# A change to a kernel

A Trainium2 kernel in raw Bass. Each change is traced through the code before it is run; then its result is given, and at the end why.

## The inputs

From the reference program:

~~~python
D_MODEL = 1024
BATCH = 1
SEQ = 512
DEPTH = 1
D_CONV = 1024
CONV_WIDTH = 31
RWKV_HEAD = 64
RWKV_HEADS = D_MODEL // RWKV_HEAD
D_RWKV = RWKV_HEADS * RWKV_HEAD
DECAY_LORA = 64
AAA_LORA = 64
TS_WIDTH = 3 * D_RWKV + DECAY_LORA + AAA_LORA
SPLITS = (D_CONV, 2 * D_CONV, 3 * D_CONV, 3 * D_CONV + TS_WIDTH, 3 * D_CONV + TS_WIDTH + D_RWKV, 3 * D_CONV + TS_WIDTH + D_RWKV + D_MODEL)
D_IN = 3 * D_CONV + TS_WIDTH + D_RWKV + 2 * D_MODEL
RWKV_SPLITS = (D_RWKV, 2 * D_RWKV, 3 * D_RWKV, 3 * D_RWKV + DECAY_LORA)
RMS_EPS = 1e-6
LN_EPS = 1e-5
GN_EPS = 64e-5
L2_EPS = 1e-12
DEPTH_2 = 2
CHUNK = 64
N_META = 16
Q_BLOCK = 128
N_A = max(1, DEPTH_2 // 2)
N_B = DEPTH_2 - N_A
N_HEADS = 8
A_HEAD_DIM = D_MODEL // N_HEADS
A_KV_HEADS = 2
IDX_HEADS = 8
IDX_DIM = 64
TOPK_MAX = 256
A_Q = N_HEADS * A_HEAD_DIM
A_KV = A_KV_HEADS * A_HEAD_DIM
A_IDXQ = IDX_HEADS * IDX_DIM
A_IN = A_Q + 2 * A_KV + A_IDXQ + IDX_DIM + IDX_HEADS
B_HEAD_DIM = D_MODEL // (2 * N_HEADS)
def setup_inputs(seed=0):
    out = dict(first_inputs(seed))
    for name, value in second_inputs(seed + 1).items():
        if name != "x":
            out[name + "_2"] = value
    return out
def setup_inputs(seed=0):
    import zlib
    import numpy as np
    out = dict(_drawn_inputs(seed))
    spreads = {}
    factors = {'ada_b': 3.27,
     'conv_b': 7.898,
     'conv_ln_b': 8.0,
     'rwkv_w2': 7.831,
     'rwkv_a0': 3.773,
     'rwkv_gn_b': 7.48,
     'qn_a_2': 5.697,
     'kn_a_2': 5.196,
     'lam_q1_2': 4.857,
     'lam_k1_2': 4.694,
     'lam_q2_2': 6.633,
     'conv_b_2': 4.414,
     'kn_b_2': 3.287,
     'qn_b_2': 3.739,
     'subln_b_2': 2.695}
    for name, (base, spread) in spreads.items():
        noise = np.random.default_rng([zlib.crc32(name.encode()), seed]).standard_normal(out[name].shape)
        drawn = base * np.exp(spread * noise) if base else spread * noise
        out[name] = __import__('jax').numpy.asarray(drawn.astype(out[name].dtype))
    for name, factor in factors.items():
        out[name] = (out[name] * factor).astype(out[name].dtype)
    return out
~~~

## The kernel

This version passes the check below. Parts that the changes do not touch are left out, as marked.

~~~python
from contextlib import ExitStack
from itertools import chain
import math
import numpy as np
import concourse.bass as bass
from concourse import mybir
F32 = mybir.dt.float32
F32R = mybir.dt.float32r
ALU = mybir.AluOpType
ACT = mybir.ActivationFunctionType
P = 128
S = 512
T = 528
HT = 264
# ... lines 15 to 18 left out
LOW = -3.0e38
LAM_INIT = 0.8 - 0.6 * math.exp(-0.3)
NRAW, NSPL = 5, 3
ON_POOL = ("w_in", "a_in", "out", "a_out", "b_out", "conv_out")
BEFORE = "pffftpfffftpfffffpfffffpftffffff"
# ... lines 24 to 29 stand in the diff
    for name, n in [("c", 8), ("ada_b", 24), ("norm_g", 8), ("conv_k", 31 * 8), ("conv_b", 8),
# ... lines 31 to 41 left out
CI, CONE, CBLK, CPAIR, CLEV = 0, 128, 256, 384, 512
CEYE2 = CLEV + 6 * 64
CSCAN = CEYE2 + 64
CEPS = CSCAN + 512
NC = CEPS + 8
EPS = (1e-6, 1e-5, 64e-5)
# ... lines 48 to 55 left out
def plan_units():
    units = []
# ... lines 58 to 86 left out
    for j in range(8):
# ... lines 88 to 99 stand in the diff
        for j in range(8):
            for k0, nk in ((0, 8), (8, 8), (16, 6)):
                units.append((f"down{layer}", j * P, k0, nk))
    return units
SIGNALS = {
# ... lines 105 to 130 left out
    "dve_out": "y mm conv_add conv_sum mean conv_centred conv_sq conv_normed conv_gated y2 gated mixed m x2",
# ... lines 132 to 138 stand in the diff
    "lo_pool": "lo_pool",
# ... lines 140 to 156 left out
    def at(self, step, *key):
        assert not self.known or (step, *key) in self.value, (step, key)
        return self.sems[SIGNAL_OF[step]], self.value.get((step, *key), 1)
class Waits:
    def __init__(self, engine):
        self.engine, self.seen = engine, {}
    def wait_ge(self, sem, value):
        if self.seen.get(id(sem), 0) < value:
            self.seen[id(sem)] = value
            self.engine.wait_ge(sem, value)
# ... lines 167 to 169 left out
def build(nc, wall, xT, vecs, consts, onehot, relt, lora, metaT, outT, gdram, odram):
    ctx = ExitStack()
    with ctx:
        tally = Tally(lambda name: ctx.enter_context(nc.semaphore("s_" + name)))
        up, at = tally.up, tally.at
# ... lines 175 to 179 left out
        def grid(t, k):
            return t.rearrange("p (k n) -> p k n", k=k)
        PS = ctx.enter_context(nc.psum_tensor("PS", [P, 8, 512], F32))
# ... lines 183 to 196 left out
        con = keep("con", NC)
# ... lines 198 to 201 left out
        def col(name, j=0):
            return vec[:, VEC[name] + j:VEC[name] + j + 1]
        def cst(first, n=128, parts=P):
            return con[0:parts, first:first + n]
        epscol = {x: con[:, CEPS + n:CEPS + n + 1] for n, x in enumerate(EPS)}
        ident, ones, blk = cst(CI), cst(CONE), cst(CBLK)
# ... lines 208 to 214 left out
        sq0 = grid(sb("sq", z1 + 16384, 2 * S), 2)
        acc0 = sb("acc", z1 + 20480, S)
# ... lines 217 to 240 left out
        AM, PQ = parts(tmp("AM", 1024)), parts(tmp("PQ", 1024))
# ... lines 242 to 256 left out
        rowsof = [slice(0, 64), slice(64, 128)]
# ... lines 258 to 275 left out
        HOFF = room - base - 8 * T * 4
        H = grid(sb("H", HOFF, 8 * T), 8)
# ... lines 278 to 283 left out
        NOFF = HOFF - 2 * 8 * T * 4
        m = [top]
        def blockmem(name, cols, dt=F32, parts=P):
            t = sb(name, m[0], cols, dt, parts)
            m[0] += (cols * 4 + 31) // 32 * 32
            assert m[0] <= NOFF, name
            return t
        nhi, nlo = grid(sb("nhi", NOFF, 8 * T, F32R), 8), grid(sb("nlo", NOFF + 8 * T * 4, 8 * T, F32R), 8)
        sq = grid(blockmem("sq3", 2 * T), 2)
        acc, rstd = blockmem("acc3", 536), blockmem("rstd3", 536)
# ... lines 294 to 305 left out
        vT = blockmem("vT", T)
        Vk = grid(blockmem("Vk", 5 * 256), 5)
# ... lines 308 to 311 left out
        PTa = [grid(blockmem("PT", 5 * P), 5)]
        stt_a = blockmem("stt", 64)
# ... lines 314 to 320 stand in the diff
        for layer in range(2):
# ... lines 322 to 327 left out
        olo_b = grid(sb("olo_b", m[0], 8 * T, F32R), 8)
        kB = grid(blockmem("kB", 8 * T), 8)
        Vb = grid(blockmem("Vb", 5 * 1024), 5)
        ohi_b = grid(sb("ohi_b", m[0], 8 * T, F32R), 8)
        qB = grid(blockmem("qB", 8 * T), 8)
        Lb = grid(blockmem("Lb", 6 * T), 6)
# ... lines 334 to 339 stand in the diff
            if n <= 512:
                return [(PS[:, b, 0:n], 0, n)]
            return [(PS[:, b, 0:HT], 0, HT), (PS[:, b + 1, 0:HT], HT, HT)]
        def psv(n, b):
            return PS[:, b, 0:n] if n <= 512 else PS[:, b:b + 2, 0:HT]
        def sv(ap, n):
            return ap if n <= 512 else ap.rearrange("p (a n) -> p a n", a=2)
        def rows_of(i):
            return (0, 16, 16) if i == 4 else (16 + P * i, P, WIDTH[i])
        def tz(h, i):
            return TZ[0:16, h, 400:416] if i == 4 else TZ[:, h, T - WIDTH[i]:T]
        units = plan_units()
        NU = len(units)
        offs, slot, LO = [], [], []
        n = s = 0
        for what, _, _, nk in units:
# ... lines 356 to 363 left out
        banks = {}
# ... lines 365 to 370 left out
        class Count:
            def __init__(self):
                self.next, self.done = 0, 0
            def take(self):
                while units[self.next][0] == "ada":
                    self.next += 1
                self.next += 1
                return self.next - 1
            def ahead(self, upto):
                was, self.done = self.done, max(self.done, min(upto, NU))
                return range(was, self.done)
        def run(order, **parts):
            for name in order:
                next(parts[name], None)
# ... lines 385 to 390 stand in the diff
        def turned_by(name, n):
            return (("b_PT_act" if name == "b" and n % 2 == 0 else name + "_PT"), n)
        def attention_steps():
            return [(h, i) for h in range(8) for i in (3, 2, 1, 0, 4)]
        def tensor(e):
            on = Waits(e)
            count = Count()
            def product(what, hi_, lo_, outs, rhs=None, start=True, stop=True, k0=0, order=None):
                i = count.take()
                assert units[i][0] == what, (i, units[i], what)
                nk, cuts = units[i][3], (whi[slot[i]], wlo[slot[i]])
                on.wait_ge(*at("hi", i))
                for k in range(nk):
                    if k:
# ... lines 405 to 411 stand in the diff
                        for n, (out, lo, w) in enumerate(outs):
                            q = e.matmul(out, cuts[a][:, k * P:(k + 1) * P], (hi_, lo_)[b][:, kr, lo:lo + w],
                                         start=start and k == 0 and a == b == 0, stop=stop and k == nk - 1 and a == 1)
                    if k == nk - 1:
                        q.then_inc(*up("unit", i))
# ... lines 417 to 501 left out
                def turn(name, src, *then):
                    b = bank((name, j), *then)
                    for t in range(4):
                        q = e.transpose(PS[:, b, t * P:(t + 1) * P], src(t), ident)
                    q.then_inc(*up("turned", name, j))
# ... lines 507 to 682 left out
            def bank_free(b, *then):
                for step in free2[b]:
                    on.wait_ge(*at(*step))
                free2[b] = then
            later = []
            def flush():
                while later:
                    later.pop(0)()
            def sums(src, n, b, mat):
                for out, lo, w in halves(n, b):
                    q = e.matmul(out, mat, src[:, lo:lo + w], start=True, stop=True)
                return q
# ... lines 695 to 733 left out
            def select():
                on.wait_ge(*at("ki"))
                for i in range(4):
# ... lines 737 to 746 left out
                        yield
# ... lines 748 to 757 stand in the diff
                normed("a_in", ("ka_raw", k), beside=sel)
                head_norm("ka", k, ones)
            for k in range(2):
# ... lines 761 to 767 stand in the diff
            for _ in sel:
                pass
            def attention(name, maps, qk, values, head, PT, Ls):
                flush()
                steps = attention_steps()
# ... lines 773 to 836 left out
            def qk_a(h, s, n):
                if n % 5 == 0:
# ... lines 839 to 851 stand in the diff
                for j in range(22):
                    for n in range(2):
                        normed(f"up{layer}", ("U", layer, j, n), (lambda k: on.wait_ge(*at(rhs, k))) if j == n == 0 else None)
                residual(f"down{layer}", f"ffn{layer}", fhi[layer], flo[layer], f"f{layer}", 3, last=layer == 1)
            residual("a_out", "res_a", ohi_a, olo_a, "oa")
            ffn(0, "res_a_n")
# ... lines 858 to 896 stand in the diff
        def scalar(e):
            on = Waits(e)
            count = Count()
# ... lines 900 to 904 left out
            def act(out, src, func, **kw):
                if func in (ACT.Ln, ACT.Exp):
                    log_exp()
                elif func in (ACT.Sigmoid, ACT.Silu, ACT.Tanh):
                    table[0] = func
                return e.activation(out, src, func, **kw)
# ... lines 911 to 919 left out
            def passed():
                ahead(count.take() + 3)
# ... lines 922 to 925 left out
            def power(dst, n, b, scale, eps, log, rsqrt):
                log_exp()
                act(sv(dst[:, 0:n], n), psv(n, b), ACT.Ln, scale=scale, bias=epscol[eps]).then_inc(*up(*log))
                on.wait_ge(*at(*log))
                act(dst[:, 0:n], dst[:, 0:n], ACT.Exp, scale=-0.5).then_inc(*up(*rsqrt))
# ... lines 931 to 1135 left out
            def flush():
                while later:
                    later.pop(0)()
            def normed(beside=None):
                if beside:
                    for _ in range(7):
                        next(beside, None)
                passed()
                flush()
# ... lines 1145 to 1171 left out
            act(kiT[64:128, :], kiT[0:64, :], ACT.Copy).then_inc(*up("ki"))
# ... lines 1173 to 1175 left out
            act(wtok[:, :, :], grid(PS[:, 4, 0:32], 4), ACT.Copy).then_inc(*up("wtok"))
            def select():
                for i in range(4):
                    q0, nq, w = rows_of(i)
                    for h in range(8):
# ... lines 1181 to 1183 left out
                        act(sv(rel[:, h % 2, 0:w], w), psv(w, (4, 6)[h % 2]), ACT.Relu, scale=0.125).then_inc(*up("rel", i, h))
                        yield
# ... lines 1186 to 1201 stand in the diff
            a_last = count.next - 1
            for _ in sel:
                pass
            def attention(name, maps, head, PT, Ls, st_, dst, dst_free):
                flush()
                steps = attention_steps()
                ring = 3 if maps == 2 else 2
                parts = []
                def cells(n, s):
                    c0 = 8 * (n % 3) + 4 * s
                    nq = rows_of(steps[n][1])[1]
                    return [st_[0:nq, c0 + k:c0 + k + 1] for k in range(3)]
# ... lines 1214 to 1268 left out
            attention("a", 1, head_a, PTa, La, stt_a, oTa, lambda h: on.wait_ge(*at("oa", h)))
            def residual(what, name, gname, gj, n_units, last=False):
                for j in range(8):
# ... lines 1272 to 1276 left out
                    if j == 0:
                        on.wait_ge(*at("unit", what))
                    act(nhi[:, j, :], H[:, j, :], ACT.Copy, scale=col(gname, gj + j)).then_inc(*up(name + "_hi", j))
                    if j >= 2:
                        on.wait_ge(*at(name + "_squares", j - 2))
# ... lines 1282 to 1288 stand in the diff
                        w0 = VEC["conv_w_2"] + layer * 132 + n * 22 + j
# ... lines 1290 to 1293 left out
                        act(V2[n], U0[layer][n][:, 0:T], ACT.Identity, scale=vec[:, w0:w0 + 1],
                            bias=vec[:, bc:bc + 1]).then_inc(*up("tap0", layer, j, n))
                    on.wait_ge(*at("taps", layer, j, 0))
                    act(V2[0], V2[0], ACT.Silu).then_inc(*up("f_silu", layer, j))
# ... lines 1298 to 1343 stand in the diff
            assert count.next == NU
        def vector(e):
            on = Waits(e)
            count = Count()
# ... lines 1348 to 1371 left out
            def passed():
                ahead(count.take() + 3)
                return count.next - 1
# ... lines 1375 to 1669 left out
            def operand_lo(k, gcol, name):
                e.scalar_tensor_tensor(nlo[:, k, :], H[:, k, :], gcol, nhi[:, k, :].bitcast(F32), ALU.mult,
                                       ALU.subtract).then_inc(*up(name, k))
# ... lines 1673 to 1689 left out
            def flush():
                while later:
                    later.pop(0)()
            turn2 = [0]
            def a_pair():
                turn2[0] += 1
                return 2 * ((turn2[0] - 1) % 2)
# ... lines 1697 to 1704 left out
            def evac(dst, b, i, *name):
                on.wait_ge(*at("unit", i))
                e.tensor_tensor(sv(dst, T), psv(T, b), sv(rstd[:, 0:T], T), ALU.mult).then_inc(*up(*name))
# ... lines 1708 to 1805 left out
                def cells(n, s):
                    c0 = 8 * (n % 3) + 4 * s
                    nq = rows_of(steps[n][1])[1]
                    return [st_[0:nq, c0 + k:c0 + k + 1] for k in range(3)]
# ... lines 1810 to 1868 left out
            def bias_a(n, h, i):
                if i == 4:
                    return tz(h, i)
                on.wait_ge(*at("bias", n))
                return MB[n % 2][:, 0:WIDTH[i]]
            def head_a(h, n):
                yield
                on.wait_ge(*at("oa_hi", h))
# ... lines 1877 to 1883 stand in the diff
                    operand_lo(j, col(gname, gj + j), name + "_n")
                    on.wait_ge(*at(name + "_sq", j))
                    accumulate(j, sq[:, j % 2, :], acc[:, 0:T], name + "_squares")
                for j in range(8):
# ... lines 1888 to 1891 left out
                        rest(j - 1)
# ... lines 1893 to 1902 stand in the diff
# ... lines 1903 to 1909 left out
                        e.scalar_tensor_tensor(V2[n], U0[layer][n][:, 1:1 + T], vec[:, w0 + 44:w0 + 45], V2[n], ALU.mult,
                                               ALU.add).then_inc(*up("tap1", layer, j, n))
                        on.wait_ge(*at("tap1", layer, j, n))
                        e.scalar_tensor_tensor(V2[n], U0[layer][n][:, 2:2 + T], vec[:, w0 + 88:w0 + 89], V2[n], ALU.mult,
                                               ALU.add).then_inc(*up("taps", layer, j, n))
# ... lines 1915 to 1917 left out
# ... lines 1918 to 1973 stand in the diff
        def gpsimd(e):
            on = Waits(e)
            count = Count()
            def ahead(upto):
                for i in count.ahead(upto):
                    if units[i][0] != "ada" and LO[i] == "lo_pool":
                        w = slice(0, units[i][3] * P)
                        on.wait_ge(*at("hi", i))
                        e.tensor_tensor(wlo[slot[i]][:, w], raw[i % NRAW][:, w], whi[slot[i]][:, w].bitcast(F32),
                                        ALU.subtract).then_inc(*up("lo_pool", i))
            def passed():
                ahead(count.take() + 3)
# ... lines 1986 to 2082 left out
            def normed(beside=None):
                if beside:
                    for _ in range(7):
                        next(beside, None)
                passed()
                next(scaling, None)
# ... lines 2089 to 2101 left out
                e.tensor_tensor(MB[n % 2][:, 0:w], tz(h, i), mask[i][:, :], ALU.add).then_inc(*up("bias", n))
# ... lines 2103 to 2197 left out
    for what, c0, k0, nk in plan_units():
# ... lines 2199 to 2212 left out
    lam = np.zeros((P, 4), np.float32)
# ... lines 2214 to 2235 left out
~~~

## The check

Each version is built for the chip and then run in the instruction-level simulator with its race detector on. The run must end, and the outputs must be finite and agree with the reference within bounds. A version can fail by a data race, a semaphore race, a deadlock, NaN or inf, wrong values, a read of memory that it has not written, or a refusal by the build. The simulator fills memory that was never written with NaN and refuses most reads of bytes that still belong to an earlier tile.

## Change 1, to the kernel above

~~~diff
--- before.py
+++ after.py
@@ -24,6 +24,8 @@
 PERIOD = ("c" "sc" "sc" "sc" "sc" "s" "fftftftftftff" "cscpsc" "t" "cpsc" "cpsc" "tt" "csc" "tt" "cccps" "ffffftfff"
           "c" "fpffftftftff" "cc" "ftftftftffff")
 SLOT = 1024
+BESIDE = "agagagagg" "agagagag" "agagagag" "aagaag" "aaaag"
+AFTER = "ag" * 10
 VEC = {}
 def _columns():
     at = 0
@@ -88,12 +90,14 @@
         units.append(("a_out", j * P, 0, 8))
     for layer in range(2):
         if layer:
-            for j in range(16):
-                units.append(("b_kv", j * P, 0, 8))
             for j in (0, 4, 1, 5, 2, 6, 3, 7):
                 units.append(("b_q", j * P, 0, 8))
-            for j in range(8):
-                units.append(("b_out", j * P, 0, 8))
+            for p in range(4):
+                for j in (p, 4 + p, 8 + 2 * p, 9 + 2 * p):
+                    units.append(("b_kv", j * P, 0, 8))
+            for k0 in (0, 4):
+                for j in range(8):
+                    units.append(("b_out", j * P, k0, 4))
         for j in range(22):
             units.append((f"up{layer}", j * P, 0, 8))
             units.append((f"up{layer}", 2816 + j * P, 0, 8))
@@ -132,7 +136,7 @@
     "dve_norm": "n0 x3_squares stats_0 stats_1 stats_meta",
     "dve_a": "ki_raw wi qi score ka_raw round above equal ranks picked ka va qa_raw qa",
     "dve_a_maps": "a_max a_neg a_inv a_PT a_PT_end oa",
-    "dve_rows": "res_a res_a_n res_a_squares ffn0 ffn0_n ffn0_squares res_b res_b_n res_b_squares ffn1 n2",
+    "dve_rows": "res_a res_a_n res_a_squares ffn0 ffn0_n ffn0_squares res_b1 res_b res_b_n res_b_squares ffn1 n2",
     "dve_ffn": "U_zero U tap1 taps f_gated f0 f1",
     "dve_b": "lam_pr lam_diff lam kb_raw kb vb qb_raw qb",
     "dve_b_maps": "b_max b_neg b_inv b_lam b_weights b_PT b_PT_end ob_f ob",
@@ -314,7 +318,7 @@
         ohi_a = grid(sb("ohi_a", m[0], 8 * T, F32R), 8)
         qall = grid(blockmem("qall", 8 * T), 8)
         PTa.append(grid(blockmem("PT2", 5 * P), 5))
-        sqh, oTa = acc, sq
+        sqh, oTa, vTb = acc, sq, sq
         gq, gsub = small[:, 56:58], small[:, 58:59]
         onecol = con[:, CONE:CONE + 1]
         fhi, flo, U0 = [], [], []
@@ -334,6 +338,7 @@
         PTb = [grid(blockmem("PTb", 5 * P), 5)]
         oTb = grid(blockmem("oT", 3 * T), 3)
         PTb.append(grid(blockmem("PTb2", 5 * P), 5))
+        sqb = blockmem("sqb", 536)
         stt_b, lam = small[:, 16:48], small[:, 48:56]
         place = [0, 4, 1, 5, 2, 6, 3, 7]
         def halves(n, b):
@@ -385,6 +390,12 @@
             for name in "cspft":
                 for _ in parts[name]:
                     pass
+        def run_beside(attend, made):
+            for name in "g" * 32 + 8 * BESIDE + AFTER:
+                next(attend if name == "a" else made, None)
+            for part in (attend, made):
+                for _ in part:
+                    pass
         shifts = [unit for j in range(-2, 9) for unit in fills(j) if unit[0] in ("low", "mix")]
         def nothing():
             return iter(())
@@ -405,7 +416,7 @@
                         yield
                     if rhs:
                         rhs(k0 + k)
-                    kr = order[k] if order else k0 + k
+                    kr = order[k0 + k] if order else k0 + k
                     for a, b in ((0, 0), (0, 1), (1, 0)):
                         if a and not k:
                             on.wait_ge(*at(LO[i], i))
@@ -748,10 +759,10 @@
                     for _ in range((3 if w == 144 else 16) + 2):
                         yield
             sel = select()
-            def turn_v(src, t_free):
+            def turn_v(src, b):
                 for c in range(5):
                     n = P if c < 4 else 16
-                    bb, c0 = (4, c * P) if c < 4 else (5, 0)
+                    bb, c0 = (b, c * P) if c < 4 else (b + 1, 0)
                     q = e.transpose(PS[0:n, bb, c0:c0 + P], src[:, c * P:c * P + n], ident)
                 return q
             for k in range(2):
@@ -761,7 +772,7 @@
                 normed("a_in", ("va", k), beside=sel)
                 on.wait_ge(*at("va", k))
                 bank_free(4, ("Vk", k))
-                turn_v(vT, None).then_inc(*up("va_turned", k))
+                turn_v(vT, 4).then_inc(*up("va_turned", k))
             for h in range(8):
                 normed("a_in", ("qa_raw", h), beside=sel)
                 head_norm("qa", h, ones)
@@ -839,13 +850,13 @@
                     on.wait_ge(*at("qa", h))
                 return slice(0, P), qall[:, h, :], kT[:, h // 4, :]
             attention("a", 1, qk_a, lambda h, c, m_: Vk[0:m_, c, (h // 4) * P:(h // 4 + 1) * P], lambda h: nothing(), PTa, La)
-            def residual(what, name, hi_, lo_, rhs, n_units=1, order=None, last=False):
+            def residual(what, name, hi_, lo_, rhs, n_units=1, order=None, last=False, first=0):
                 for j in range(8):
                     b = pair_of_banks((name, j))
                     for c in range(n_units):
                         full(what, hi_, lo_, [(PS[:, b, 0:S], 16, S)] if last else halves(T, b),
                              (lambda k: on.wait_ge(*at(rhs, k))) if j == 0 else None,
-                             start=(c == 0), stop=(c == n_units - 1), k0=8 * c, order=order)
+                             start=(c == 0), stop=(c == n_units - 1), k0=first + 8 * c, order=order)
                 if not last:
                     norm_end(name)
             def ffn(layer, rhs):
@@ -858,39 +869,108 @@
             on.wait_ge(*at("lam_pr"))
             bank_free(4, ("lam_exp",))
             e.matmul(PS[:, 4, 0:2], con[0:64, CONE:CONE + 128], lam[0:64, 0:2], start=True, stop=True).then_inc(*up("lam_sum"))
-            for k in range(8):
-                normed("b_kv", ("kb_raw", k), (lambda k: on.wait_ge(*at("ffn0_n", k))) if k == 0 else None)
-                head_norm("kb", k, blk)
-            for k in range(8):
-                normed("b_kv", ("vb", k))
-                def turn_vb(k=k):
-                    on.wait_ge(*at("vb", k))
-                    bank_free(4, ("Vb", k))
-                    turn_v(qB[:, 6 + k % 2, :], None).then_inc(*up("vb_turned", k))
-                later.append(turn_vb)
             for h in (0, 2, 4, 6):
                 for kt in (h // 2, 4 + h // 2):
-                    normed("b_q", ("qb_raw", kt), (lambda k: on.wait_ge(*at("n2", k))) if (h, kt) == (0, 0) else None)
+                    normed("b_q", ("qb_raw", kt), (lambda k: on.wait_ge(*at("ffn0_n", k))) if (h, kt) == (0, 0) else None)
                     head_norm("qb", kt, blk)
-            def qk_b(h, s, n):
-                kt = 4 * s + h // 2
-                if n % 5 == 0:
-                    on.wait_ge(*at("qb", kt))
-                return rowsof[h % 2], qB[:, kt, :], kB[:, kt, :]
-            def head_b(h):
-                yield
-                on.wait_ge(*at("ob_sq", h))
-                for k in range(2):
-                    for step in free2[2 * k]:
+            def made_beside():
+                def steps_of(what, b, hi_, lo_, rhs=None, order=None):
+                    for k, _ in enumerate(product(what, hi_, lo_, halves(T, b), rhs, order=order)):
+                        if k == 3 or (k == 1 and what == "b_out"):
+                            flush()
+                        yield
+                for p in range(4):
+                    for k in (p, 4 + p):
+                        b = banks["kb", k] = pair_of_banks(("kb_log", k))
+                        yield from steps_of("b_kv", b, nhi, nlo, (lambda k: on.wait_ge(*at("n2", k))) if k == 0 else None)
+                        def norm_k(k=k, b=b):
+                            on.wait_ge(*at("kb_sq", k))
+                            sums(sqh, T, b, blk).then_inc(*up("kb_sum", k))
+                        later.append(norm_k)
+                        yield
+                    for k in (2 * p, 2 * p + 1):
+                        b = banks["vb", k] = pair_of_banks(("Vb", k))
+                        yield from steps_of("b_kv", b, nhi, nlo)
+                        def turn_vb(k=k, b=b):
+                            on.wait_ge(*at("vb", k))
+                            turn_v(vTb[:, k % 2, :], b).then_inc(*up("vb_turned", k))
+                        later.append(turn_vb)
+                        yield
+                for j in range(8):
+                    b = pair_of_banks(("res_b1", j))
+                    yield from steps_of("b_out", b, ohi_b, olo_b, (lambda k: on.wait_ge(*at("ob", k))) if j == 0 else None, place)
+                    yield
+            def attend():
+                steps = attention_steps()
+                N = len(steps)
+                free_s, free_t, free_o = {4: free2[4], 5: free2[4]}, [free2[6]], [free2[6]]
+                def scores_free(bb, *then):
+                    for b in bb:
+                        for step in free_s[b]:
+                            on.wait_ge(*at(*step))
+                        free_s[b] = then
+                def scores(n, s):
+                    h, i = steps[n]
+                    q0, nq, w = rows_of(i)
+                    rows, kt = rowsof[h % 2], 4 * s + h // 2
+                    if n % 5 == 0:
+                        on.wait_ge(*at("qb", kt))
+                        on.wait_ge(*at("kb", kt))
+                    scores_free((4, 5) if w > 512 else (4 + s,), ("b_max", n, s))
+                    for out, lo, m_ in halves(w, 4 if w > 512 else 4 + s):
+                        q = e.matmul(out[0:nq, :], qB[rows, kt, q0:q0 + nq], kB[rows, kt, lo:lo + m_], start=True, stop=True)
+                    q.then_inc(*up("b_scores", n, s))
+                def turn(n):
+                    h, i = steps[n]
+                    q0, nq, w = rows_of(i)
+                    L = Lb[:, 2 * (n % 3), :]
+                    whole, rem = w // P, w % P
+                    on.wait_ge(*at("b_weights", n))
+                    if whole:
+                        for step in free_t[0]:
+                            on.wait_ge(*at(*step))
+                        free_t[0] = [turned_by("b", n)]
+                        for c in range(whole):
+                            q = e.transpose(PS[:, 6, c * P:c * P + nq], L[0:nq, c * P:(c + 1) * P], con[0:nq, CI:CI + nq])
+                        q.then_inc(*up("b_turned", n, 0))
+                    for step in free_o[0]:
                         on.wait_ge(*at(*step))
-                    q = e.matmul(PS[:, 1 + 2 * k, 0:HT], ones, sqh[:, k * HT:(k + 1) * HT], start=True, stop=True)
-                q.then_inc(*up("ob_sum", h))
-                yield
-                for k in range(2):
-                    free2[2 * k] = [*free2[2 * k], ("ob_log", h)]
-                yield
-            attention("b", 2, qk_b, lambda h, c, m_: Vb[0:m_, c, h * P:(h + 1) * P], head_b, PTb, Lb)
-            residual("b_out", "res_b", ohi_b, olo_b, "ob", order=place)
+                    e.transpose(PS[0:rem, 7, 256:256 + nq], L[0:nq, whole * P:w],
+                                con[0:nq, CI:CI + nq]).then_inc(*up("b_turned", n, 1))
+                def apply(n):
+                    h, i = steps[n]
+                    q0, nq, w = rows_of(i)
+                    pt, nt = PTb[n % 2], (w + P - 1) // P
+                    on.wait_ge(*at("Vb", h))
+                    on.wait_ge(*at("b_PT_end", n))
+                    if w >= P:
+                        on.wait_ge(*at(*turned_by("b", n)))
+                    for c in range(nt):
+                        m_ = min(P, w - c * P)
+                        q = e.matmul(PS[:, 7, 0:nq], Vb[0:m_, c, h * P:(h + 1) * P], pt[0:m_, c, 0:nq], start=(c == 0), stop=(c == nt - 1))
+                    q.then_inc(*up("b_applied", n))
+                    free_o[0] = [("b_o", n)]
+                for n in range(N + 6):
+                    if n < N:
+                        scores(n, 0)
+                    yield
+                    if n < N:
+                        scores(n, 1)
+                    yield
+                    if 3 <= n <= N + 2:
+                        apply(n - 3)
+                    yield
+                    if 2 <= n <= N + 1:
+                        turn(n - 2)
+                    if n >= 8 and n % 5 == 3:
+                        h = n // 5 - 1
+                        on.wait_ge(*at("ob_sq", h))
+                        scores_free((4, 5), ("ob_log", h))
+                        sums(sqb, T, 4, ones).then_inc(*up("ob_sum", h))
+                    yield
+                free2[4], free2[6] = [*free_s[4], *free_s[5]], [*free_t[0], *free_o[0]]
+            run_beside(attend(), made_beside())
+            residual("b_out", "res_b", ohi_b, olo_b, "ob", order=place, first=4)
             ffn(1, "res_b_n")
             flush()
             assert count.next == NU
@@ -1186,16 +1266,16 @@
                     for _ in range((3 if w == 144 else 16) + 2):
                         yield
             sel = select()
-            def turned_v(dst, k):
-                act(dst[:, 0:4, k * P:(k + 1) * P], grid(PS[:, 4, :], 4), ACT.Copy)
-                return act(dst[0:16, 4, k * P:(k + 1) * P], PS[0:16, 5, 0:P], ACT.Copy)
+            def turned_v(dst, k, b):
+                act(dst[:, 0:4, k * P:(k + 1) * P], grid(PS[:, b, :], 4), ACT.Copy)
+                return act(dst[0:16, 4, k * P:(k + 1) * P], PS[0:16, b + 1, 0:P], ACT.Copy)
             for k in range(2):
                 normed(sel)
                 head_norm("ka", k, kT[:, k, :], 4, 1.0 / 128, ("ka", k - 1) if k else None)
             for k in range(2):
                 normed(sel)
                 on.wait_ge(*at("va_turned", k))
-                turned_v(Vk, k).then_inc(*up("Vk", k))
+                turned_v(Vk, k, 4).then_inc(*up("Vk", k))
             for h in range(8):
                 normed(sel)
                 head_norm("qa", h, qall[:, h, :], 4, 1.0 / 128, ("qa", h - 1) if h else ("ka", 1))
@@ -1282,7 +1362,7 @@
                     act(sq[:, j % 2, :], H[:, j, :], ACT.Square).then_inc(*up(name + "_sq", j))
                 if not last:
                     norm_end(name)
-            def ffn(layer, gname=None):
+            def ffn(layer, gname=None, gj=0):
                 for j in range(22):
                     for n in range(2):
                         normed()
@@ -1298,46 +1378,114 @@
                     on.wait_ge(*at("f_gated", layer, j))
                     act(fhi[layer][:, j, :], V2[1], ACT.Copy).then_inc(*up("f_hi", layer, j))
                 up_last = count.next - 1
-                residual(up_last, f"ffn{layer}", gname, 0, 3, last=gname is None)
+                residual(up_last, f"ffn{layer}", gname, gj, 3, last=gname is None)
             residual(a_last, "res_a", "ln_ffn_g_2", 0, 1)
-            ffn(0, "kv_norm_g_2")
+            ffn(0, "ln_attn_g_2", 8)
             on.wait_ge(*at("lam_sum"))
             act(lam[:, 2:4], PS[:, 4, 0:2], ACT.Exp).then_inc(*up("lam_exp"))
-            for k in range(8):
-                normed()
-                head_norm("kb", k, kB[:, k, :], 4, 1.0 / 64, ("kb", k - 1) if k else None)
-            for k in range(8):
-                normed()
-                def turn_vb(k=k):
-                    on.wait_ge(*at("vb_turned", k))
-                    turned_v(Vb, k).then_inc(*up("Vb", k))
-                later.append(turn_vb)
-            on.wait_ge(*at("unit", count.next - 1))
-            for k in range(8):
-                act(nhi[:, k, :], H[:, k, :], ACT.Copy, scale=col("ln_attn_g_2", 8 + k)).then_inc(*up("n2_hi", k))
-            was = ("kb", 7)
+            was = None
             for h in (0, 2, 4, 6):
                 for kt in (h // 2, 4 + h // 2):
                     normed()
                     head_norm("qb", kt, qB[:, kt, :], 4, 1.0 / 64, was)
                     was = ("qb", kt)
-            b_last = count.next - 1
-            def head_b(h, n):
-                on.wait_ge(*at("b_o", n))
-                on.wait_ge(*(at("ob_f", h - 1) if h else at(*was)))
-                act(sqh[:, 0:T], oTb[:, h % 3, :], ACT.Square).then_inc(*up("ob_sq", h))
-                yield
-                yield
-                on.wait_ge(*at("ob_sum", h))
-                act(sv(sqh[:, 0:T], T), PS[:, 1:4:2, 0:HT], ACT.Ln, scale=1.0 / 128, bias=epscol[1e-6]).then_inc(*up("ob_log", h))
-                on.wait_ge(*at("ob_log", h))
-                act(sqh[:, 0:T], sqh[:, 0:T], ACT.Exp, scale=-0.5).then_inc(*up("ob_rs", h))
-                yield
-                if h % 2:
-                    for h2 in (h - 1, h):
-                        on.wait_ge(*at("ob_f", h))
-                        act(ohi_b[:, place[h2], :], oTb[:, h2 % 3, :], ACT.Copy).then_inc(*up("ob_hi", h2))
-            attention("b", 2, head_b, PTb, Lb, stt_b, oTb, lambda h: on.wait_ge(*at("ob", h)))
+            on.wait_ge(*at("unit", count.next - 1))
+            for k in range(8):
+                act(nhi[:, k, :], H[:, k, :], ACT.Copy, scale=col("kv_norm_g_2", k)).then_inc(*up("n2_hi", k))
+            def made_beside():
+                prior = [was]
+                def steps_of(nk, at_step):
+                    for k in range(nk - 1):
+                        if k == at_step:
+                            flush()
+                        yield
+                    passed()
+                for p in range(4):
+                    for k in (p, 4 + p):
+                        yield from steps_of(8, 3)
+                        on.wait_ge(*at("kb_raw", k))
+                        on.wait_ge(*at(*prior[0]))
+                        act(sqh[:, 0:T], kB[:, k, :], ACT.Square).then_inc(*up("kb_sq", k))
+                        prior[0] = ("kb", k)
+                        def norm_k(k=k):
+                            on.wait_ge(*at("kb_sum", k))
+                            power(sqh, T, banks["kb", k], 1.0 / 64, 1e-6, ("kb_log", k), ("kb_rs", k))
+                        later.append(norm_k)
+                        yield
+                    for k in (2 * p, 2 * p + 1):
+                        yield from steps_of(8, 3)
+                        def turn_vb(k=k):
+                            on.wait_ge(*at("vb_turned", k))
+                            turned_v(Vb, k, banks["vb", k]).then_inc(*up("Vb", k))
+                        later.append(turn_vb)
+                        yield
+                for j in range(8):
+                    yield from steps_of(4, 1)
+                    yield
+            def attend():
+                steps = attention_steps()
+                N = len(steps)
+                def cell(n, s, k):
+                    nq, c = rows_of(steps[n][1])[1], 8 * (n % 3) + 4 * s + k
+                    return stt_b[0:nq, c:c + 1]
+                def scores(n):
+                    h, i = steps[n]
+                    q0, nq, w = rows_of(i)
+                    on.wait_ge(*at("b_neg", n))
+                    for s in range(2):
+                        L = Lb[0:nq, 2 * (n % 3) + s, 0:w]
+                        act(L, L, ACT.Exp, bias=cell(n, s, 1), accum_out=cell(n, s, 2)).then_inc(*up("b_exp", n, s))
+                def weights(n):
+                    h, i = steps[n]
+                    q0, nq, w = rows_of(i)
+                    L = Lb[0:nq, 2 * (n % 3), 0:w]
+                    on.wait_ge(*at("b_inv", n))
+                    act(L, L, ACT.Copy, scale=cell(n, 0, 2)).then_inc(*up("b_scaled", n))
+                def turn(n):
+                    h, i = steps[n]
+                    q0, nq, w = rows_of(i)
+                    whole = w // P
+                    if whole and turned_by("b", n)[0] == "b_PT_act":
+                        on.wait_ge(*at("b_turned", n, 0))
+                        if n >= 2:
+                            on.wait_ge(*at("b_applied", n - 2))
+                        act(PTb[n % 2][:, 0:whole, :], PS[:, 6, 0:whole * P].rearrange("p (t n) -> p t n", n=P),
+                            ACT.Copy).then_inc(*up("b_PT_act", n))
+                def apply(n):
+                    h, i = steps[n]
+                    q0, nq, w = rows_of(i)
+                    on.wait_ge(*at("b_applied", n))
+                    if n % 5 == 0 and h > 2:
+                        on.wait_ge(*at("ob", h - 3))
+                    act(oTb[:, h % 3, q0:q0 + nq], PS[:, 7, 0:nq], ACT.Copy).then_inc(*up("b_o", n))
+                    if n % 5 == 4:
+                        on.wait_ge(*at("b_o", n))
+                        if h:
+                            on.wait_ge(*at("ob_f", h - 1))
+                        act(sqb[:, 0:T], oTb[:, h % 3, :], ACT.Square).then_inc(*up("ob_sq", h))
+                for n in range(N + 6):
+                    yield
+                    if n < N:
+                        scores(n)
+                    yield
+                    if 3 <= n <= N + 2:
+                        apply(n - 3)
+                    if 1 <= n <= N:
+                        weights(n - 1)
+                    yield
+                    if 2 <= n <= N + 1:
+                        turn(n - 2)
+                    if n >= 8 and n % 5 == 3:
+                        h = n // 5 - 1
+                        on.wait_ge(*at("ob_sum", h))
+                        power(sqb, T, 4, 1.0 / 128, 1e-6, ("ob_log", h), ("ob_rs", h))
+                    if n >= 15 and n % 10 == 5:
+                        for h in (n // 5 - 3, n // 5 - 2):
+                            on.wait_ge(*at("ob_f", h))
+                            act(ohi_b[:, place[h], :], oTb[:, h % 3, :], ACT.Copy).then_inc(*up("ob_hi", h))
+                    yield
+            run_beside(attend(), made_beside())
+            b_last = max(i for i in range(NU) if units[i][0] == "b_kv")
             residual(b_last, "res_b", "ln_ffn_g_2", 8, 1)
             ffn(1)
             flush()
@@ -1877,7 +2025,7 @@
                 e.tensor_tensor(olo_a[:, h, :], oTa[:, h % 2, :], ohi_a[:, h, :].bitcast(F32),
                                 ALU.subtract).then_inc(*up("oa", h))
             attention("a", 1, bias_a, lambda n, nq, L, sms: None, head_a, PTa, La, stt_a)
-            def residual(name, gname, gj, n_units, last=False):
+            def residual(name, gname, gj, n_units, last=False, after=None):
                 n, c0 = (S, 16) if last else (T, 0)
                 def rest(j):
                     on.wait_ge(*at(name + "_hi", j))
@@ -1893,10 +2041,12 @@
                     on.wait_ge(*at("unit", i))
                     if j == 0 and name == "res_a":
                         on.wait_ge(*at("H_scaled", 7))
+                    if after:
+                        on.wait_ge(*at(after, j))
                     e.tensor_tensor(sv(H[:, j, c0:], n), psv(n, b), sv(H[:, j, c0:], n), ALU.add).then_inc(*up(name, j))
                 if not last:
                     rest(7)
-            def ffn(layer, gname=None):
+            def ffn(layer, gname=None, gj=0):
                 for j in range(22):
                     for n in range(2):
                         b, i = normed()
@@ -1918,56 +2068,130 @@
                     on.wait_ge(*at("f_hi", layer, j))
                     e.tensor_tensor(flo[layer][:, j, :], V2[1], fhi[layer][:, j, :].bitcast(F32),
                                     ALU.subtract).then_inc(*up(f"f{layer}", j))
-                residual(f"ffn{layer}", gname, 0, 3, last=gname is None)
+                residual(f"ffn{layer}", gname, gj, 3, last=gname is None)
             residual("res_a", "ln_ffn_g_2", 0, 1)
-            ffn(0, "kv_norm_g_2")
+            ffn(0, "ln_attn_g_2", 8)
             pr, vl = lam[0:64, 0:2], VEC["lam"]
             e.tensor_tensor(pr, vec[0:64, vl:vl + 2], vec[0:64, vl + 2:vl + 4], ALU.mult).then_inc(*up("lam_pr"))
             on.wait_ge(*at("lam_exp"))
             e.tensor_tensor(lam[:, 4:5], lam[:, 3:4], lam[:, 2:3], ALU.subtract).then_inc(*up("lam_diff"))
             on.wait_ge(*at("lam_diff"))
             e.tensor_scalar(lam[:, 4:5], lam[:, 4:5], -LAM_INIT, None, ALU.add).then_inc(*up("lam"))
-            for k in range(8):
-                b, i = normed()
-                if k == 0:
-                    on.wait_ge(*at("ffn0_rstd"))
-                head_norm("kb", k, kB[:, k, :], col("kn_b_2"), b, i)
-            for k in range(8):
-                b, i = normed()
-                if k > 1:
-                    on.wait_ge(*at("Vb", k - 2))
-                evac(qB[:, 6 + k % 2, :], b, i, "vb", k)
-            for k in range(8):
-                on.wait_ge(*at("n2_hi", k))
-                operand_lo(k, col("ln_attn_g_2", 8 + k), "n2")
             for h in (0, 2, 4, 6):
                 for kt in (h // 2, 4 + h // 2):
                     b, i = normed()
-                    if kt == 3:
-                        on.wait_ge(*at("Vb", 7))
+                    if kt == 0:
+                        on.wait_ge(*at("ffn0_rstd"))
                     head_norm("qb", kt, qB[:, kt, :], gq[:, 1:2], b, i)
-            def combine_b(n, nq, L, sms):
-                on.wait_ge(*at("b_inv", n, 1))
-                e.tensor_tensor(sms[1], sms[1], lam[0:nq, 4:5], ALU.mult).then_inc(*up("b_lam", n))
-                on.wait_ge(*at("b_lam", n))
-                on.wait_ge(*at("b_scaled", n))
-                e.scalar_tensor_tensor(L[0], L[1], sms[1], L[0], ALU.mult, ALU.add).then_inc(*up("b_weights", n))
-            def head_b(h, n):
-                ot = oTb[:, h % 3, :]
-                yield
-                yield
-                on.wait_ge(*at("ob_rs", h))
-                e.scalar_tensor_tensor(ot, ot, gsub, sqh[:, 0:T], ALU.mult, ALU.mult).then_inc(*up("ob_f", h))
-                yield
-                if h % 2:
-                    for h2 in (h - 1, h):
-                        on.wait_ge(*at("ob_hi", h2))
-                        e.tensor_tensor(olo_b[:, place[h2], :], oTb[:, h2 % 3, :], ohi_b[:, place[h2], :].bitcast(F32),
-                                        ALU.subtract).then_inc(*up("ob", h2))
+            for k in range(8):
+                on.wait_ge(*at("n2_hi", k))
+                operand_lo(k, col("kv_norm_g_2", k), "n2")
+            def made_beside():
+                def steps_of(nk, at_step):
+                    for k in range(nk - 1):
+                        if k == at_step:
+                            flush()
+                        yield
+                for p in range(4):
+                    for k in (p, 4 + p):
+                        b = a_pair()
+                        yield from steps_of(8, 3)
+                        i = count.take()
+                        evac(kB[:, k, :], b, i, "kb_raw", k)
+                        def norm_k(k=k):
+                            on.wait_ge(*at("kb_rs", k))
+                            e.scalar_tensor_tensor(kB[:, k, :], kB[:, k, :], col("kn_b_2"), sqh[:, 0:T], ALU.mult,
+                                                   ALU.mult).then_inc(*up("kb", k))
+                        later.append(norm_k)
+                        ahead(i + 3)
+                        yield
+                    for k in (2 * p, 2 * p + 1):
+                        b = a_pair()
+                        yield from steps_of(8, 3)
+                        i = count.take()
+                        if k > 1:
+                            on.wait_ge(*at("vb_turned", k - 2))
+                        evac(vTb[:, k % 2, :], b, i, "vb", k)
+                        ahead(i + 3)
+                        yield
+                for j in range(8):
+                    b = a_pair()
+                    yield from steps_of(4, 1)
+                    i = count.take()
+                    on.wait_ge(*at("unit", i))
+                    e.tensor_tensor(sv(H[:, j, :], T), psv(T, b), sv(H[:, j, :], T), ALU.add).then_inc(*up("res_b1", j))
+                    ahead(i + 3)
+                    yield
+            def attend():
+                steps = attention_steps()
+                N = len(steps)
+                def cells(n, k):
+                    nq = rows_of(steps[n][1])[1]
+                    return stt_b[0:nq, 8 * (n % 3):8 * (n % 3) + 8].rearrange("p (s k) -> p s k", s=2)[:, :, k]
+                def scores(n, s):
+                    h, i = steps[n]
+                    q0, nq, w = rows_of(i)
+                    L = Lb[0:nq, 2 * (n % 3) + s, 0:w]
+                    pv = PS[0:nq, 4 + s, 0:w] if w <= 512 else PS[0:nq, 4:6, 0:HT]
+                    on.wait_ge(*at("b_scores", n, s))
+                    if s == 0 and n >= 3:
+                        on.wait_ge(*at("b_turned", n - 3, 1))
+                    e.tensor_tensor_reduce(sv(L, w), pv, sv(tz(h, i), w), 1.0, LOW, ALU.add, ALU.max,
+                                           cells(n, 0)[:, s:s + 1]).then_inc(*up("b_max", n, s))
+                    if s:
+                        on.wait_ge(*at("b_max", n, 1))
+                        e.tensor_scalar(cells(n, 1), cells(n, 0), -1.0, None, ALU.mult).then_inc(*up("b_neg", n))
+                def weights(n):
+                    h, i = steps[n]
+                    q0, nq, w = rows_of(i)
+                    L, sums = [Lb[0:nq, 2 * (n % 3) + s, 0:w] for s in range(2)], cells(n, 2)
+                    on.wait_ge(*at("b_exp", n, 1))
+                    e.reciprocal(sums, sums).then_inc(*up("b_inv", n))
+                    on.wait_ge(*at("b_inv", n))
+                    e.tensor_tensor(sums[:, 1:2], sums[:, 1:2], lam[0:nq, 4:5], ALU.mult).then_inc(*up("b_lam", n))
+                    on.wait_ge(*at("b_lam", n))
+                    on.wait_ge(*at("b_scaled", n))
+                    e.scalar_tensor_tensor(L[0], L[1], sums[:, 1:2], L[0], ALU.mult, ALU.add).then_inc(*up("b_weights", n))
+                def turn(n):
+                    h, i = steps[n]
+                    q0, nq, w = rows_of(i)
+                    whole, rem = w // P, w % P
+                    pt = PTb[n % 2]
+                    if n >= 2:
+                        on.wait_ge(*at("b_applied", n - 2))
+                    if whole and turned_by("b", n)[0] != "b_PT_act":
+                        on.wait_ge(*at("b_turned", n, 0))
+                        e.tensor_copy(pt[:, 0:whole, :],
+                                      PS[:, 6, 0:whole * P].rearrange("p (t n) -> p t n", n=P)).then_inc(*up("b_PT", n))
+                    on.wait_ge(*at("b_turned", n, 1))
+                    e.tensor_copy(pt[0:rem, whole, 0:nq], PS[0:rem, 7, 256:256 + nq]).then_inc(*up("b_PT_end", n))
+                for n in range(N + 6):
+                    if n < N:
+                        scores(n, 0)
+                    yield
+                    if n < N:
+                        scores(n, 1)
+                    yield
+                    if 1 <= n <= N:
+                        weights(n - 1)
+                    yield
+                    if 2 <= n <= N + 1:
+                        turn(n - 2)
+                    if n >= 9 and n % 5 == 4:
+                        h = n // 5 - 1
+                        on.wait_ge(*at("ob_rs", h))
+                        e.scalar_tensor_tensor(oTb[:, h % 3, :], oTb[:, h % 3, :], gsub, sqb[:, 0:T], ALU.mult,
+                                               ALU.mult).then_inc(*up("ob_f", h))
+                    if n >= 15 and n % 10 == 5:
+                        for h in (n // 5 - 3, n // 5 - 2):
+                            on.wait_ge(*at("ob_hi", h))
+                            e.tensor_tensor(olo_b[:, place[h], :], oTb[:, h % 3, :], ohi_b[:, place[h], :].bitcast(F32),
+                                            ALU.subtract).then_inc(*up("ob", h))
+                    yield
             on.wait_ge(s_tz, 32)
             on.wait_ge(*at("TZ", 1))
-            attention("b", 2, lambda n, h, i: tz(h, i), combine_b, head_b, PTb, Lb, stt_b)
-            residual("res_b", "ln_ffn_g_2", 8, 1)
+            run_beside(attend(), made_beside())
+            residual("res_b", "ln_ffn_g_2", 8, 1, after="res_b1")
             ffn(1)
             flush()
             assert count.next == NU
~~~

### Trace

1. The diff in order.
 - `BESIDE`/`AFTER`: an interleave string for two generators.
 - Units: `b_q` before `b_kv`, `b_kv` as K,K,V,V per `p`, `b_out` as 16 units of 4 k-tiles.
 - `SIGNALS`: adds `res_b1`.
 - SBUF: `vTb = sq`, new `sqb` of 536 columns.
 - `run_beside`; `kr = order[k0 + k]`; `turn_v`/`turned_v` take a bank.
 - `residual` gains `first`, `after`; `ffn` gains `gj`.
 - On tensor, scalar and vector, layer 1 becomes `made_beside` (pairs 0 and 2) and `attend` (banks 4 to 7).

2. Interleave counts. A `b_kv` unit has nk 8: seven yields in `steps_of` plus one, so 16 units take 128. A `b_out` unit takes 4, eight take 32, total 160. `attend` yields 46*4 = 184 times. `BESIDE` holds 20 a and 16 g; eight copies give 160 and 128, with 32 g before and 10 of each after. Head r starts at a = 20r, loop 5r, and g = 32+16r. Block p of K and V ends at g = 32(p+1), exactly where head 2p starts. The three engines use the same counts.

3. Are K and V ready at head 2p in queue order? `norm_k` for tile 4+p flushes at index 3 of unit `vb` 2p, inside block p. `turn_vb` for 2p flushes in unit 2p+1. `turn_vb` for 2p+1 flushes in the next block, before head 2p+1 begins. `apply` waits `at("Vb", h)` and `scores` waits `at("kb", kt)`, so the order is both signalled and free of a cycle here.

4. `b_out` first half. It begins at g = 128, the start of head 6, loop 30, and waits `ob` 0..3. Vector emits `ob` at loops 15 (h 0,1), 25 (2,3), 35 (4,5) and 45 (6,7); 45 is the last loop of range(46). Loop 25 precedes loop 30. `order[k0 + k]` gives rows [0,4,1,5] for k0 = 0; the later `residual` with `first=4` gives [2,6,3,7] and waits `ob` 4..7. Units at k0 = 0 and 4 match these halves. H receives both sums, and the second waits `at(after, j)`.

5. Do `ohi_b` and `olo_b` overwrite live tiles? `ohi_b` is laid at the offset of `qB`, `olo_b` at that of `kB`. Heads 0,1 use tiles 0 and 4, and `place` gives 0 and 4. The writes follow `ob_f` of the odd head, which follows `b_o` of that head's last step, hence all its scores. K tiles 0 and 4 were finished in block 0 and are not rewritten. No overlap with a live tile.

6. `attend` dependencies, loop n. Vector max(n) needs `b_turned(n-3,1)`, tensor loop n-1. Scalar exp(n) needs `b_neg(n)`, same loop, earlier segment. Vector weights(n-1) needs `b_exp(n-1,1)`, loop n-1, and `b_scaled(n-1)`, scalar loop n, which needs only `b_inv`. Tensor apply(n-3) needs `b_PT_end(n-3)`, vector loop n-1. Tensor turn(n-2) needs `b_weights(n-2)`, vector loop n-1. The head chain is square at 5h+7, sum at 5h+8, `ob_f` at 5h+9; h = 7 gives 42, 43, 44. The `oTb` wait for `ob` h-3 at h = 3 falls in loop 18, after loop 15; at h = 5, loop 28 after 25. No cycle appears.

7. Bank 7 holds the product at columns 0:128 and the short transpose at 256. The Trainium skill's PSUM page says that two engines on one bank and quadrant collide even at different columns. turn(n) waits `b_o(n-1)`, so the scalar read is over; apply(n) waits `b_PT_end(n)`, so the vector read is over. The next turn waits `b_o(n)`. Bank 6 is held by `free_t`: the last `turned_by`.

8. Banks 4 and 5. Width 528 spans both and `scores_free((4, 5))` waits both lists. The head sum waits both and leaves `ob_log` in both. Is `free2[4]` stale when `free_s` is built? The generator body first runs after 32 g, by which time the deferred `qb` 7 norm has flushed at index 3 of the first K unit. The captured list is therefore the later one.

9. Pairs 0 and 2. K evacuates, squares, and only then does `blk` sum into the same pair; `kb_log` frees it. V transposes into the evacuated pair after `vb`, and `Vb` frees it. The unit after next reuses the pair, after the flush in the unit between. `a_pair` alternates 0, 2; the tensor allocator's body is left out, though it is called once per unit here.

10. Scratch. `sqh` (acc): `prior` starts at ("qb", 7), then each square waits the earlier `kb`; the log, which reads the sum in PSUM and writes over the squares, waits `kb_sum`. `vTb` (sq): V tile k waits `vb_turned` k-2, and scalar's `turned_v` has waited `vb_turned` 7 before the next squares write `sq`. `sqb`: written by the square, read by the sum, rewritten after `ob_sum`; square h waits `ob_f` h-1. These close on printed waits.

11. Statistics cells: 8*(n%3)+4s+k reaches 22 of 32. `cells(n, k)` is [nq,2] with step 4, in SBUF, legal for VectorE. Accumulator column 2 of step n is written after `b_neg(n)`, whose counter lies past `b_weights(n-3)`. The reciprocal's second column is changed by `b_lam` while scalar reads the first only.

12. Norm operands. `nhi` takes `ln_attn_g_2` for Q, then `kv_norm_g_2` after `at("unit", count.next - 1)`, the last Q unit; vector's `n2` waits each `n2_hi`, and the first K unit waits `n2`. H is altered by `res_b1` only after those reads. `res_b` rewrites `nhi` after the last `b_kv`. Q evacuation waits `ffn0_rstd` at kt 0.

13. Weight splits. Scalar `passed()` after unit i cuts up to i+2, which with three slots needs unit i-1. Vector evacuates i before `ahead(i + 3)`; tensor at i+1 needs only cuts made after i-1. The Pool's walk in layer 1 and the DMA issue are left out; `b_out` is in `ON_POOL` and grows by 8 units, so its pacing cannot be read. `sqb` adds 2144 bytes under an assert whose total cannot be formed.

14. Forecast. No fault survives in the printed lines. The riskiest new access is the short transpose sharing bank 7 with the product; `free_o[0] = [("b_o", n)]` together with the `b_PT_end` wait closes it. The remaining doubt is the unseen Pool walk and the space total. A pass is expected.

Verdict before the run: it passes the check (chance of passing: 77 in 100).

### Result

The version passed the check. It also gave the right result on a Trainium2 chip.

## Why change 1 passed

A near version failed with a data race:

~~~text
PsumBankConflict: PSUM bank conflict (core 0): PE WRITE(PS) and the earlier DVE READ(PS) both use PSUM bank 7, partitions 0-31, and nothing orders them: the earlier instruction is DVE instruction #1609 and engine PE is only synchronized with DVE instructions through #1608.
Prior Instruction I-23197 : DVE TensorCopy wait:S[s_b_maps]>=8 out=[dt.float32@PTb_183_set+512:[[640, 16], [1, 128]]] in=[dt.float32@PS_set+3840:[[4096, 16], [1, 128]]]  update:S[s_dve_b_maps]++1
[cut]
~~~

From that version to this one:

~~~diff
--- before.py
+++ after.py
@@ -958,9 +958,9 @@
                         scores(n, 1)
                     yield
+                    if 3 <= n <= N + 2:
+                        apply(n - 3)
+                    yield
                     if 2 <= n <= N + 1:
                         turn(n - 2)
-                    yield
-                    if 3 <= n <= N + 2:
-                        apply(n - 3)
                     if n >= 8 and n % 5 == 3:
                         h = n // 5 - 1
@@ -1469,11 +1469,11 @@
                         scores(n)
                     yield
+                    if 3 <= n <= N + 2:
+                        apply(n - 3)
                     if 1 <= n <= N:
                         weights(n - 1)
+                    yield
                     if 2 <= n <= N + 1:
                         turn(n - 2)
-                    yield
-                    if 3 <= n <= N + 2:
-                        apply(n - 3)
                     if n >= 8 and n % 5 == 3:
                         h = n // 5 - 1
@@ -2175,7 +2175,7 @@
                     if 1 <= n <= N:
                         weights(n - 1)
+                    yield
                     if 2 <= n <= N + 1:
                         turn(n - 2)
-                    yield
                     if n >= 9 and n % 5 == 4:
                         h = n // 5 - 1
~~~

The easiest place to break is bank 7, shared by the product (columns 0:128) and the short transpose (from 256). `turn(m)` has no wait on `b_PT_end(m-1)`. It is safe because each tensor loop issues `apply(n - 3)` before `turn(n - 2)`. `apply(m-1)` contains `on.wait_ge(*at("b_PT_end", n))`, so the vector copy of step m-1 is over before `turn(m)` writes; `free_o[0] = [("b_o", n)]` then also makes that turn wait for the scalar read of the product.

The near version issued the turn first. The message's read at `PS+3840` is 7*512+256, the short transpose, copied into `PTb`; 16 rows and `s_b_maps>=8` fit step 0, whose `b_turned(0,1)` is the eighth increment on the tensor engine after six scores and `b_turned(0,0)`. The message does not name the writer; it is likely `turn(1)`. That turn's latest wait on vector was `b_weights(1)`, and there the copy for even step 0 comes right after `weights(1)`, which matches "only synchronized ... through #1608" against #1609.

The deciding rule, two engines in one bank and quadrant need an order, stands in the message and in the Trainium skill's PSUM page. The version also gave the right result on the chip.

The trace in hindsight. The forecast was right. Step 7 decided it: `apply(n)` waits `b_PT_end(n)`, and the next turn follows it and waits `b_o(n)`.

Step 6 is false at "`b_neg(n)`, same loop, earlier segment": both stand in the second segment, after the first `yield`; no cycle follows.

Step 5 is false at "The writes follow `ob_f` of the odd head" for the last pair, heads 6 and 7: its first `ohi_b` write, in loop 45, waits `ob_f` of the even head, 6. Scalar's earlier wait on `b_applied(39)`, loop 42, covers head 7's last scores.

Steps 8, 9 and 13 rested partly on left-out lines: the deferred norm, the bank allocator, the Pool walk and the space total. The result settles those for this build.

To carry over. When a software-pipelined loop is reordered and two uses share a PSUM bank, check each write against the previous step's reader on every engine: a wait inside one call may protect the next call only because of their issue order.
